# A change to a kernel

A Trainium2 kernel in raw Bass. Each change is traced through the code before it is run; then its result is given, and at the end why.

## The inputs

From the reference program:

~~~python
D_MODEL = 1024
BATCH = 1
SEQ = 256
DEPTH = 2
HEAD_DIM = 64
MIX_WIDTH = D_MODEL
N_HEADS_A = (MIX_WIDTH // 2) // (2 * HEAD_DIM)
DV_A = 2 * HEAD_DIM
N_HEADS_B = (MIX_WIDTH // 2) // HEAD_DIM
DILATED_PATTERNS = ((128, 1), (512, 4), (2048, 16))
N_HEADS_C = (MIX_WIDTH // 2) // HEAD_DIM
MOBA_BLOCK = 256
MOBA_TOPK = 3
MOBA_Q_CHUNK = 16
N_HEADS_D = (MIX_WIDTH // 2) // HEAD_DIM
FORGET_BIAS_INIT = 4.0
Q_BLOCK = 128
NUM_BUCKETS = 32
MAX_DISTANCE = 128
N_BIAS_HEADS = max(N_HEADS_A + N_HEADS_B, N_HEADS_C)
D_FF = -(-8 * D_MODEL // (3 * 256)) * 256
LN_EPS = 1e-5
DEEPNORM_ALPHA = (2 * DEPTH) ** 0.25
DEEPNORM_BETA = (8 * DEPTH) ** -0.25
ATTN_SCALE = HEAD_DIM ** -0.5
AB_SIZES = [N_HEADS_A * 2 * HEAD_DIM, N_HEADS_A * 2 * HEAD_DIM, N_HEADS_A * DV_A,
            N_HEADS_B * HEAD_DIM, N_HEADS_B * HEAD_DIM, N_HEADS_B * HEAD_DIM]
CD_SIZES = [N_HEADS_C * HEAD_DIM] * 3 + [N_HEADS_D * HEAD_DIM] * 3 + [N_HEADS_D]
IN_AB = sum(AB_SIZES)
NA_KH = 8
def setup_inputs(seed=0):
    out = dict(first_inputs(seed))
    for name, value in second_inputs(seed + 1).items():
        if name != "x":
            out[name + "_2"] = value
    return out
def setup_inputs(seed=0):
    import zlib
    import numpy as np
    out = dict(_drawn_inputs(seed))
    spreads = {}
    factors = {'b_ada': 3.955,
     'diff_subln_g': 8.0,
     'forget_b': 32.056,
     'b_ada_2': 2.797,
     'norm_g_2': 8.0,
     'qk_norm_g_2': 8.0,
     'na_rpb_2': 8.0,
     'wa_sink_2': 8.0}
    for name, (base, spread) in spreads.items():
        noise = np.random.default_rng([zlib.crc32(name.encode()), seed]).standard_normal(out[name].shape)
        drawn = base * np.exp(spread * noise) if base else spread * noise
        out[name] = jnp.asarray(drawn.astype(out[name].dtype))
    for name, factor in factors.items():
        out[name] = (out[name] * factor).astype(out[name].dtype)
    return out
~~~

## The kernel

This version passes the check below. Parts that the changes do not touch are left out, as marked.

~~~python
from contextlib import ExitStack
import numpy as np
import concourse.bass as bass
from concourse import mybir
F32 = mybir.dt.float32
F32R = mybir.dt.float32r
ALU = mybir.AluOpType
ACT = mybir.ActivationFunctionType
AX = mybir.AxisListType
P = 128
D = 1024
NT = D // P
T = 256
DFF = 2816
NF = DFF // P
DEPTH = 2
HD = 64
CW = 256
KC = 8
PIECE = 2
SPLIT = 4
# ... lines 22 to 31 left out
AK = KC * CW // AW
AG = KC // AK
# ... lines 34 to 49 left out
    for kv in range(2):
# ... lines 51 to 87 left out
    def __init__(self, sem, credit=0):
        self.sem, self.total, self.credit = sem, credit, credit
    def take(self, n):
        at = self.total
        self.total += n
        return at
class At:
    def __init__(self, reg, u, unroll, n):
        self.reg, self.u, self.unroll, self.n = reg, u, unroll, n
    def __call__(self, f):
        first = f(self.u)
        if self.reg is None:
            return first
        steps = [f(self.u + self.unroll * k) for k in range(self.n)]
        by = steps[1] - steps[0]
        assert all(b - a == by for a, b in zip(steps, steps[1:])), steps
        return self.reg * by + first if by else first
def each(eng, lo, hi, unroll, body, chain=None, links=0):
    for s in range(lo, hi):
        body(At(None, s, 1, 1))
class Chain:
    def __init__(self, eng, sem):
        self.eng, self.sem, self.k, self.reg, self.per = eng, sem, 0, None, 0
# ... lines 111 to 119 left out
    def wait(self, k):
        self.eng.wait_ge(self.sem, self.reg * self.per + k if self.reg is not None else k)
    def link(self, ins):
        self.wait(self.mark(ins))
class Chunk:
    def __init__(self, n, kind, weight, k0, kt, c0, cw, order):
        self.n, self.kind, self.weight = n, kind, weight
        self.k0, self.kt, self.c0, self.cw, self.order = k0, kt, c0, cw, order
        self.pieces = []
class Piece:
    def __init__(self, g, chunk, k0, kt):
        self.g, self.chunk, self.k0, self.kt = g, chunk, k0, kt
class Stage:
    def __init__(self, kind, *, ada=None, bias=None, bias_in=None, chunks=None, diff=None,
                 first=None, gain=None, gain_b=None, gate=None, groups=None, h_wait=None, half=None, hidden=None,
                 hi=None, host=None, items=None, koff=None, ktile=None, last_ln=None, layer=None, hosted=None,
# ... lines 136 to 142 stand in the diff
        self.hi, self.host, self.items, self.koff, self.ktile = hi, host, items, koff, ktile
        self.last_ln, self.layer, self.hosted, self.mm, self.n = last_ln, layer, hosted, mm, n
        self.name, self.nblk, self.need, self.normed, self.o_wait, self.out = name, nblk, need, normed, o_wait, out
        self.pairs, self.q_in, self.qoff, self.qtile, self.ready = pairs, q_in, qoff, qtile, ready
        self.rmm, self.ro, self.root, self.rows, self.sums, self.scale = rmm, ro, root, rows, sums, scale
# ... lines 148 to 154 stand in the diff
class Item:
    def __init__(self, what, chunk, grp, host, n):
        self.what, self.chunk, self.grp, self.host, self.n = what, chunk, grp, host, n
class Rows:
    def __init__(self, chunks, host, grp):
        self.chunks, self.host, self.grp = chunks, host, grp
class Half:
    def __init__(self, n, p, qt, nb, q, k, qoff, koff, vblk, vcol, vw, vrow, bias, sink, diff, out):
        self.n, self.p, self.qt, self.nb, self.q, self.k = n, p, qt, nb, q, k
        self.qoff, self.koff, self.vblk, self.vcol, self.vw, self.vrow = qoff, koff, vblk, vcol, vw, vrow
# ... lines 165 to 167 left out
class Step:
    def __init__(self, g, u, host, gg, ug):
        self.g, self.u, self.host, self.gg, self.ug = g, u, host, gg, ug
# ... lines 171 to 174 left out
def _build(nc, ctx, a, c, out):
# ... lines 176 to 180 left out
    HH = sb("H_hi", [P, NT, 2 * T], F32R)
    HL = sb("H_lo", [P, NT, 2 * T], F32R)
    RAWS = sb("raw_weights", [P, RAW, KC * CW])
    WH = sb("weight_hi", [P, SPLIT, PIECE * CW], F32R)
    WL = sb("weight_lo", [P, SPLIT, PIECE * CW], F32R)
# ... lines 186 to 222 left out
    AH = region("hidden_hi", [P, NF, 2 * T], F32R)
    AL = region("hidden_lo", [P, NF, 2 * T], F32R)
# ... lines 225 to 264 left out
    BANK = [ctx.enter_context(nc.psum_tensor(f"bank{b}", [P, 512], F32)) for b in range(8)]
    PAIR = [(BANK[0], BANK[1]), (BANK[2], BANK[3])]
# ... lines 267 to 273 left out
    lo_done = (sem("lo_done_even"), sem("lo_done_odd"))
# ... lines 275 to 295 left out
    qn_sq, qn_sums, qn_root = Tally(sem("qknorm_sq")), Tally(sem("qknorm_sums")), Tally(sem("qknorm_root"))
# ... lines 297 to 301 left out
    second = Tally(sem("second_map_scaled"))
# ... lines 303 to 309 left out
    CHUNKS, PIECES, GROUPS, ADA = [], [], [], []
# ... lines 311 to 314 left out
    def chunk(kind, w, k0, kt, c0, cw=CW, order=None):
        ch = Chunk(len(CHUNKS), kind, w, k0, kt, c0, cw, order)
# ... lines 317 to 332 left out
    ADA_CHUNKS = [24, 24, 36, 36]
    def vectors(ch):
        m, at = ch.order
        return 1 if m < 2 or (m == 3 and at * AW >= 5 * D) else 2
    def ada_chunk():
        m, k = ada_at["m"], ada_at["c"]
        ch = chunk("a", view(W["ada"][m]), AK * (k % AG), AK, AW * (k // AG), AW, order=(m, k // AG))
        ADA.append(ch)
        ada_at["c"] += 1
        if ada_at["c"] == ADA_CHUNKS[m]:
            ada_at.update(m=m + 1, c=0)
        return ch
    PLAN = []
# ... lines 346 to 362 left out
    def item_tiles(it):
        kind = it.what[0]
        return [12] if kind == "kv" else [(0 if kind == "q" else 8) + it.what[1] + j for j in range(2)] \
            if kind in "qk" else []
    def add(kind, **k):
        now = dict(h_wait=h_ready.total, o_wait=o_done.total, x=x_ready.total,
                   bias_in=bias_in.total, last_ln=False)
        PLAN.append(Stage(kind, **{**now, **k}))
        return PLAN[-1]
    def ada_run(n):
        add("ada", chunks=[ada_chunk() for _ in range(n)], hosted=len(ADA))
    def need(ada, last):
        n = sum(ADA_CHUNKS[:ada]) + D // CW * (last + 1)
        assert n <= len(ADA), (n, len(ADA))
        return n // AG
    def mod(kind, ada, shift, scale, n, gain=None, gain_b=None, last_ln=False):
        s = add(kind, ada=ada, shift=shift, scale=scale, n=n, gain=gain, gain_b=gain_b, last_ln=last_ln,
                need=None if last_ln else need(ada, max(shift, scale)))
        if kind != "mod":
# ... lines 382 to 384 left out
            if kind == "ln":
                s.mean, s.cen = mean_mm.take(1), centred.take(8)
        if kind == "ln":
            s.x_out = x_ready.take(1)
        if not last_ln:
            s.src = mod_src.take(8) if kind != "mod" else None
            s.hi, s.t2, s.h = (t.take(8) for t in (mod_hi, mod_t2, h_ready))
    def ffn(w_in, w_out, n, ada, gate, half, hosted, first):
# ... lines 393 to 400 stand in the diff
            ready=act_ready.take(11), host=host)
        groups = []
        for m in range(4):
            cs = [chunk("g", view(w_out), k, min(KC, NF - k), CW * m) for k in range(0, NF, KC)]
            groups.append(Rows(chunks=cs, host=ada_chunk() if steps[-1].host and m < 3 else None,
                               grp=group("dve")))
        add("proj", n=n, groups=groups, ada=ada, gate=gate, half=half, hidden=True, first=first,
            ready=act_ready.total, x_out=x_ready.take(1),
            need=need(ada, gate))
    def w_out(w, n, ada, gate, first, hosted):
        groups = [Rows(chunks=[chunk("g", view(w), 0, KC, CW * m)], host=ada_chunk() if m < hosted else None,
                       grp=group("dve")) for m in range(4)]
        all_hosted = len(ADA) if ada == 3 else None
        add("proj", hosted=all_hosted, n=n, groups=groups, ada=ada, gate=gate, half=False, hidden=False, first=first,
            ready=o_done.total, x_out=x_ready.take(1),
            need=need(ada, gate))
    def qkv(w, items, n, hosted, q_n, layer):
        st = add("qkv", n=n, items=[], ready=h_ready.total, first=n == T, layer=layer)
        for c0, what in items:
            if what[0] == "forget":
# ... lines 421 to 427 stand in the diff
        if layer >= 2:
            st.sq, st.sums, st.root, st.rstd = qn_sq.take(13), qn_sums.take(13), qn_root.take(4), qn_rstd.take(4)
            st.rows = {t: q_n if t < 8 else n for t in range(13)}
            st.mm, st.take = {}, {}
            for at in sorted(QK_AT):
                for what in QK_AT[at]:
                    if what[0] in ("spread", "rope", "dup"):
                        st.mm[what], st.take[what] = qn_mm.take(1), qn_read.take(1)
            st.bias_in = bias_in.total + 16 * 34
        st.hosted = len(ADA)
        state.update(q_in=st.done, normed=None, hosted=st.hosted)
    def heads(qtile, ktile, vcol, out, bias, sink=None, diff=False, nblk=lambda qt: 4, qoff=0, koff=0, vblk=0,
              vrow=640, vw=P):
        return [Half(n=0, p=p, qt=qt, nb=nblk(qt), q=qtile(p), k=ktile(p), qoff=qoff, koff=koff, vblk=vblk,
                     vcol=vcol(p), vw=vw, vrow=vrow, bias=bias and (lambda hh, p=p, qt=qt: bias(p, hh, qt)),
                     sink=None if sink is None else sink(p), diff=diff, out=out(p))
                for p in range(4) for qt in range(2)]
    def attention(halves, sub=None):
        s = add("attn", halves=halves, sub=sub, **state)
        s.bias_in = bias_in.total
        for n, h in enumerate(halves):
# ... lines 449 to 451 left out
            h.sk = sink_done.take(2) if h.sink is not None else None
            h.pb = probs.take(h.units)
            h.second = second.take(1) if h.diff else None
            h.pv = pv_done.take(1)
            h.o = o_done.take(1) if h.qt else o_done.total
        for n, h in enumerate(halves):
            h.tu, h.cp = turned.take(h.slots), copied.take(h.slots)
            if sub and n == sub[1]:
                s.sub_cp = copied.take(2)
        at = 0
        for h in halves:
            h.pt = at
            at += h.slots
    def causal_heads(q, k, vcol, out_tile, bias, diff=False):
# ... lines 466 to 486 left out
    qkv(a["w_in_cd"][0],
# ... lines 488 to 490 left out
    add("bias", what="t5", rows=(12, 8), take=bias_in.take(16 * 9))
    attention(causal_heads(0, 0, 0, 0, t5(lambda p, hh: 2 * p + hh))
              + causal_heads(4, 4, 512, 4, lambda p, hh, qt: CAUSAL[:, T - P * (qt + 1):T]))
    FORGET = PLAN[-1].halves[8:]
    w_out(a["w_o"][1], T, 1, 2, True, 3)
    mod("ln", 1, 3, 4, T, gain=16, gain_b=48)
    ffn(a["w_ffn_in"][1], a["w_ffn_out"][1], T, 1, 5, False, True, True)
    mod("ln", 1, 0, 0, T, gain=24, gain_b=56, last_ln=True)
    for l in range(DEPTH):
        last = l == DEPTH - 1
        n = 2 * T
        mod("rms", 2 + l, 0, 1, n, gain=64 + 24 * l)
        ffn(a["w_ffn_up_2"][l, 0], a["w_ffn_down_2"][l, 0], n, 2 + l, 2, True, True, False)
        mod("rms", 2 + l, 3, 4, n, gain=64 + 24 * l + 8)
        qkv(a["w_in_2"][l],
            [(1024, ("k", 0)), (2048, ("kv",)), (1280, ("k", 2)), (512, ("q", 4)), (768, ("q", 6)), (0, ("q", 0)),
             (256, ("q", 2)), (1536, ("v", 0)), (1792, ("v", 256))], n, 2 if last else 5, T if last else n, 2 + l)
        add("bias", what="na", layer=l, take=bias_in.take(16 * 34))
        state["normed"] = qn_read.total
        halves = heads(lambda p: p, lambda p: p, lambda p: P * p, lambda p: p,
                       lambda p, hh, qt: BT[:, 512 * (2 * p + hh) + T * qt:512 * (2 * p + hh) + T * qt + T])
        halves += heads(lambda p: 4 + p, lambda p: 5 + p // 2, lambda p: 512 + HD * (p // 2), lambda p: 4 + p,
                        lambda p, hh, qt: WINDOW[:, qt, :], sink=lambda p: 8 * l + 2 * p, vw=HD)
        if not last:
            one = dict(nblk=lambda qt: 2, qoff=T, koff=T, vblk=2, bias=None)
            halves += heads(lambda p: p, lambda p: p, lambda p: P * p, lambda p: p, **one)
            halves += heads(lambda p: 4 + p, lambda p: 5 + p // 2, lambda p: 512 + HD * (p // 2), lambda p: 4 + p,
                            sink=lambda p: 8 * l + 2 * p, vw=HD, **one)
        attention(halves)
        n2 = T if last else 2 * T
        w_out(a["w_out_2"][l], n2, 2 + l, 5, False, 4)
        mod("rms", 2 + l, 6, 7, n2, gain=64 + 24 * l + 16)
# ... lines 523 to 528 stand in the diff
        eng.wait_ge(landed[f(at.u).n % RAW], at(lambda s: 16 * (f(s).n // RAW + 1)))
    def wait_split(eng, at, f):
        eng.wait_ge(lo_done[f(at.u).g % 2], at(lambda s: f(s).g // 2 + 1))
    def split_low(eng, at, f):
        p = f(at.u)
        ch = p.chunk
# ... lines 535 to 539 left out
    def ahead(at, f, split, late):
        p = f(at.u)
        if p.g + SPLIT >= len(PIECES):
            return
        if PIECES[p.g + SPLIT].chunk.n - p.chunk.n > RAW:
            late.append(p.g + SPLIT)
        else:
            split(at, lambda s: PIECES[f(s).g + SPLIT])
    def wait_slot(eng, at, f):
        if f(at.u).n < RAW:
            return
        before = lambda s: CHUNKS[f(s).n - RAW]
        if before(at.u).kind == "g":
            wait_split(eng, at, lambda s: before(s).pieces[-2])
            if at.reg is not None:
                eng.sem_inc(sp_waited, 1)
            wait_split(eng, at, lambda s: before(s).pieces[-1])
        else:
            eng.wait_ge(ada_used, at(lambda s: before(s).raw_order + 1))
        if at.reg is not None:
            eng.sem_inc(sp_waited, 1)
    def unroll(s):
        return 4 if s.host else 2
# ... lines 563 to 568 left out
    def _(sp):
        def load(at, f):
            ch = f(at.u)
            wait_slot(sp, at, f)
            src = ch.weight[:, ch.k0:ch.k0 + ch.kt, bass.ds(at(lambda s: f(s).c0), ch.cw)]
            sp.dma_start(raw_ap(ch.n, ch.kt, ch.cw), src).then_inc(landed[ch.n % RAW], 16)
        def load_one(ch):
            load(At(None, 0, 1, 1), lambda s: ch)
# ... lines 577 to 585 stand in the diff
            step(At(None, 10, 1, 1))
        def bias(s, part, parts):
            if part == 0:
                sp.wait_ge(skew_out, 48)
                sp.wait_ge(region_free, 1)
                sp.wait_ge(h_ready.sem, s.h_wait)
                if s.what == "na":
                    sp.wait_ge(na_out, 16)
            if s.what == "t5":
# ... lines 595 to 600 left out
            else:
                tiles, row = [], NA_ROWS * NA_WIDTH
                for q in range(4):
                    half, qt = q % 2, q // 2
                    for h in range(NA_H):
                        src = bass.AP(na_dram.tensor, (s.layer * NA_H + h) * row + (3 - q) * NA_WIDTH + 63,
# ... lines 607 to 609 left out
                if part == 0:
# ... lines 611 to 614 left out
            for dst, src in tiles[len(tiles) * part // parts:len(tiles) * (part + 1) // parts]:
                sp.dma_start(dst, src).then_inc(bias_in.sem, 16)
        for s, after in zip(PLAN, PLAN[1:] + [None]):
            if s.kind == "ada":
# ... lines 619 to 641 left out
    def _(pool):
# ... lines 643 to 680 left out
        def ffn_in(s):
            def step(at):
                t = at(lambda k: 2 * k)
                pool.wait_ge(act_hi.sem, at(lambda k: s.hi + k + 1))
                pool.tensor_tensor(AL[:, bass.ds(t, 2), 0:s.n], T2[:, :, 0:s.n],
                                   AH[:, bass.ds(t, 2), 0:s.n].bitcast(F32), ALU.subtract
                                   ).then_inc(act_ready.sem, 1)
            each(pool, 0, 10, unroll(s), step)
            step(At(None, 10, 1, 1))
        for s in PLAN:
# ... lines 691 to 701 left out
            elif s.kind == "attn":
                if s.sub:
# ... lines 704 to 707 left out
    def _(pe):
        closed, one = {"at": 0}, At(None, 0, 1, 1)
        def mm(o, w, x, start, stop):
            return pe.matmul(o, w, x, start=start, stop=stop, skip_group_check=True)
        def product(o, kt, wh, wl, xh, xl, start, stop):
            mm(o, wh, xh, start, False)
            mm(o, wh, xl, False, False)
            return mm(o, wl, xh, False, stop)
        def ada(at, f):
            close(f(at.u).raw_order)
# ... lines 718 to 721 left out
        def sum_rows(g):
            nv = vectors(ADA[AG * g])
# ... lines 724 to 728 left out
                    ins = mm(B_ADA[:, j * nv + v:j * nv + v + 1],
                             ACC[:, g % 2, v, j * P:(j + 1) * P], ones[:, 0:1], True, True)
            ins.then_inc(ada_sum, 1)
        def wait_bank(at, f):
            g = f(at.u)
# ... lines 734 to 742 stand in the diff
                for k in range(pc.kt):
                    kk = k_base + pc.k0 + k
                    if ready:
                        ready(kk)
                    for j in range(width):
                        ins = product(PAIR[grp.n % 2][j][:, 0:n], kk, wh[:, k, j * P:(j + 1) * P],
                                      wl[:, k, j * P:(j + 1) * P], xh[:, kk, 0:n], xl[:, kk, 0:n],
                                      kk == 0, kk == kt_all - 1)
                    if left:
                        ins = left(wh, wl, k, kk)
                ins.then_inc(piece_used.sem, 1)
                if hook:
                    hook(i)
        def tokens(ch, grp, n, col, cw, bank_of, at_col):
            def part(wh, wl, k, kk):
                for tt in range(n // P):
                    o = bank_of(tt)[:, at_col(tt):at_col(tt) + cw]
                    first = kk == 0 and at_col(tt) == 0
                    h, lo = HH[:, kk, tt * P:(tt + 1) * P], HL[:, kk, tt * P:(tt + 1) * P]
                    mm(o, h, wh[:, k, col:col + cw], first, False)
                    mm(o, h, wl[:, k, col:col + cw], False, False)
                    ins = mm(o, lo, wh[:, k, col:col + cw], False, kk == KC - 1)
                return ins
            return part
        def modulated(last):
            return lambda kk: pe.wait_ge(h_ready.sem, last - NT + kk + 1)
        def qk_norm(s, i, j):
            for what in QK_AT.get((i, j), ()):
                kind, t = what
                if kind == "sums":
                    if t:
                        pe.wait_ge(qn_root.sem, s.root + t)
                    for k, tile in enumerate(ROUNDS[t]):
                        pe.wait_ge(qn_sq.sem, s.sq + ROUND_END[t] - len(ROUNDS[t]) + k + 1)
# ... lines 777 to 779 left out
                elif kind in ("spread", "rope", "dup"):
                    pe.wait_ge(qn_read.sem, s.take[what] - 1)
                    o = B_T[s.take[what] % 2]
                    if kind == "spread":
                        (r, k), w = place(t), s.rows[t]
                        pe.wait_ge(spread_in, 16 * 5 * (s.layer - 1))
# ... lines 786 to 788 left out
                    elif kind == "rope":
                        pe.wait_ge(qn_read.sem, s.take["spread", t] + 1)
                        ins = mm(o[:, 0:T], rotate[:, :], qk_tile(t)[:, 0:T], True, True)
                    else:
                        pe.wait_ge(qn_read.sem, s.take["rope", 12] + 1)
                        ins = mm(o[:, :], dup[t][:, :], KB[:, 4, :], True, True)
                    ins.then_inc(qn_mm.sem, 1)
# ... lines 796 to 802 stand in the diff
                    for k in range(KC):
                        ins = product(B_STAT[0:8, 0:T], k, FH[:, k, :], FL[:, k, :], HH[:, k, 0:T], HL[:, k, 0:T],
# ... lines 805 to 833 stand in the diff
        def proj(s, norm):
            xh, xl, kt = (AH, AL, NF) if s.hidden else (HH, HL, NT)
            if not s.hidden:
                pe.wait_ge(o_done.sem, s.ready)
            def hidden(kk):
                if kk % 2 == 0:
                    pe.wait_ge(act_ready.sem, s.ready - NF // 2 + kk // 2 + 1)
            def two(at):
                for b in range(2):
                    grp = lambda k: s.groups[2 * k + b]
                    wait_bank(at, lambda k: grp(k).grp)
                    for j in range(len(grp(0).chunks)):
                        features(at, lambda k: grp(k).chunks[j], grp(at.u).grp, kt, KC * j, xh, xl, s.n,
                                 ready=hidden if s.hidden and at.u == 0 and b == 0 else None)
                    if grp(at.u).host:
                        ada(at, lambda k: grp(k).host)
                    if b or at.u:
                        sums(norm, 2 * at.u + b - 1, s.groups[2 * at.u + b - 1].grp.done)
            for k in range(2):
                two(At(None, k, 1, 1))
            if s.hosted:
                close(s.hosted)
        def setup():
# ... lines 857 to 866 left out
            for i, b in enumerate(TURN_BANKS):
# ... lines 868 to 902 left out
        def attn(s):
# ... lines 904 to 961 left out
            pe.wait_ge(ada_out, s.hosted // AG)
# ... lines 963 to 981 left out
        for before, s, after in zip([None] + PLAN, PLAN, PLAN[1:] + [None]):
# ... lines 983 to 1001 left out
    def _(act):
        chain = Chain(act, act_chain)
        late = list(range(SPLIT))
        one = At(None, 0, 1, 1)
        def split(at, f):
            p = f(at.u)
            ch = p.chunk
            wait_landed(act, at, lambda s: f(s).chunk)
# ... lines 1010 to 1055 left out
        def squares(s, m, done):
            if s.kind == "rms":
# ... lines 1058 to 1060 left out
        def stats(s, before):
            act.wait_ge(x_ready.sem, s.x)
            for t in range(6 if s.kind == "rms" and before.kind == "proj" else 0, NT):
                if s.kind == "ln":
# ... lines 1065 to 1067 left out
            bank, eps = (B_T[0], EPS[:, 0:1]) if s.kind == "ln" else (B_STAT, EPS[:, 1:2])
            act.activation(RB[:, 0:s.n], bank[:, 0:s.n], ACT.Sqrt, bias=eps, scale=1.0 / D).then_inc(rstd_sq.sem, 1)
        def modulate(s):
            act.wait_ge(ada_out, s.need)
            ad = AD[s.ada]
            def tile(at):
                par, t = at.u % 2, at(lambda k: k)
                if s.kind != "mod":
                    act.wait_ge(mod_src.sem, at(lambda k: s.src + k + 1))
                wait_apart(act, h_ready.sem, at(lambda k: s.h + k - 1), act_waited)
                for v in range(s.n // T):
                    cols = slice(v * T, v * T + T)
                    src = T1[:, par, cols] if s.kind == "rms" else \
                        X[:, bass.ds(t, 1), cols].rearrange("p o n -> p (o n)")
                    sc = GS[:, bass.ds(t, 1), v] if s.kind == "rms" else ad[:, bass.ds(at(lambda k: 8 * s.scale + k), 1), v]
# ... lines 1083 to 1088 stand in the diff
            for j, t in enumerate(item_tiles(it)):
                (r, k), w = place(t), s.rows[t]
                if r:
                    act.wait_ge(qn_sums.sem, s.sums + ROUND_END[r - 1])
                act.activation(SQUARES[k][:, 0:w], pair[j][:, 0:w], ACT.Square).then_inc(qn_sq.sem, 1)
        def qk_roots(s, i, j):
# ... lines 1095 to 1100 left out
                    act.activation(RB[rows, :], B_STAT[rows, :], ACT.Sqrt, bias=EPS[rows, 1:2], scale=1.0 / HD
                                   ).then_inc(qn_root.sem, 1)
        def qkv(s):
            if s.layer == 0:
                act.wait_ge(skew_out, 48)
            for i, it in enumerate(s.items):
# ... lines 1107 to 1113 stand in the diff
                used(one, lambda _: it.chunk.pieces[-1])
                pair, kind, n = PAIR[it.grp.n % 2], it.what[0], it.n
                if kind in "qk":
                    dst, t = (QB if kind == "q" else KB), it.what[1]
                    for j in range(2):
                        ins = act.activation(dst[:, t + j, 0:n], pair[j][:, 0:n], ACT.Copy,
                                             scale=-SCALE if s.first and kind == "q" else 1.0)
                elif kind == "v":
                    row = D if s.first else 640
                    v = VB[:, 0:n // P * row].rearrange("p (b n) -> p b n", n=row)
                    for j in range(n // T):
                        ins = act.activation(v[:, 2 * j:2 * j + 2, it.what[1]:it.what[1] + CW],
                                             pair[j][:, :].rearrange("p (b n) -> p b n", b=2), ACT.Copy)
                else:
                    v = VB[:, :].rearrange("p (b n) -> p b n", n=640)
                    act.activation(KB[:, 4, :], pair[0][:, :], ACT.Copy)
                    ins = act.activation(v[:, :, 512:640], pair[1][:, :].rearrange("p (b n) -> p b n", b=4),
                                         ACT.Copy)
                if s.layer >= 2:
                    qk_squares(s, it)
                ins.then_inc(ev_act.sem, 1)
        def ffn_in(s):
            n = s.n
            def hidden_hi(at):
                t = at(lambda k: 2 * k)
                wait_apart(act, act32.sem, at(lambda k: s.a32 + k + 1), act_waited)
# ... lines 1140 to 1146 stand in the diff
                act.activation(T1[:, 0, 0:n], PAIR[gg.n % 2][0][:, 0:n], ACT.Silu)
# ... lines 1148 to 1154 stand in the diff
            step(At(None, 10, 1, 1))
        def proj(s, norm):
            for m, g in enumerate(s.groups):
                for ch in g.chunks:
                    for p in ch.pieces:
                        ahead(one, lambda _: p, split, late)
                    if m and ch is g.chunks[0]:
                        squares(norm, m - 1, s.groups[m - 1].grp.done)
# ... lines 1163 to 1168 left out
        def attn(s):
            hs = s.halves
            def exp(h):
                first = 2 * (h.n % 2)
                act.wait_ge(nmax.sem, h.mx + 1)
                if h.sink is not None:
# ... lines 1175 to 1178 left out
                for hh in range(2) if h.sink is not None else ():
                    act.activation(ES[:, first + hh:first + hh + 1], SINK[:, h.sink + hh:h.sink + hh + 1], ACT.Exp,
                                   bias=NM[:, first + hh:first + hh + 1]).then_inc(sink_done.sem, 1)
                for hh in range(2):
                    j, nk = first + hh, P * h.nb
# ... lines 1184 to 1219 left out
        for before, s, after in zip([None] + PLAN, PLAN, PLAN[1:] + [None]):
# ... lines 1221 to 1242 left out
    def _(dve):
        chain = Chain(dve, dve_chain)
        late = list(range(SPLIT))
        closed = {"read": 0, "acc": [0, 0]}
        one = At(None, 0, 1, 1)
        def split(at, f):
            split_low(dve, at, f)
        def flush():
            while late:
                g = late.pop(0)
                split(one, lambda _: PIECES[g])
        def used(at, f):
            dve.wait_ge(piece_used.sem, at(lambda s: f(s).g + SPLIT + 1))
        def ada(at, f, part=0, parts=1):
            ch = f(at.u)
            g, first = ch.raw_order // AG, ch.raw_order % AG * AK
            if part == 0:
                if first and g > closed["read"]:
                    close(ch.raw_order)
                wait_landed(dve, at, f)
                if first == 0 and g >= 2:
                    dve.wait_ge(ada_sum, g - 1)
            w, nv = raw_ap(ch.n, AK, AW), vectors(ch)
            for k in range(AK * part // parts, AK * (part + 1) // parts):
                for v in range(nv):
                    acc = ACC[:, g % 2, v, :]
                    i = first + k if ch.order[0] < 2 else 8 + 2 * (first + k) + v
                    if first + k == 0:
                        ins = dve.tensor_scalar(acc, w[:, k, :], SILU_C[:, i:i + 1], None, ALU.mult)
                    else:
                        chain.wait(closed["acc"][v])
                        ins = dve.scalar_tensor_tensor(out=acc, in0=w[:, k, :], scalar=SILU_C[:, i:i + 1], in1=acc,
                                                       op0=ALU.mult, op1=ALU.add)
                    closed["acc"][v] = chain.mark(ins)
# ... lines 1277 to 1282 stand in the diff
                ahead(at, lambda k: f(k).pieces[i], split, late)
                if host:
                    ada(at, host, i, n)
                if hook:
                    hook(i)
# ... lines 1288 to 1291 left out
        def columns(g):
            m, at = ADA[AG * g].order
            nv, n = vectors(ADA[AG * g]), AW // P
# ... lines 1295 to 1345 left out
        def norm(s):
            n, ad = s.n, AD[s.ada]
            rms = s.kind == "rms"
# ... lines 1349 to 1352 left out
            if s.kind == "ln":
# ... lines 1354 to 1358 left out
            if s.kind != "mod":
                dve.wait_ge(rstd_sq.sem, s.rstd + 1)
                chain.link(dve.reciprocal(RB[:, 0:n], RB[:, 0:n]))
            linked = s.kind == "ln"
            def tile(at):
                par, t = at.u % 2, at(lambda k: k)
                x = flat(X[:, bass.ds(t, 1), 0:n])
                if s.kind != "mod":
# ... lines 1367 to 1369 left out
                    if rms:
# ... lines 1371 to 1379 left out
                    dve.wait_ge(mod_src.sem, at(lambda k: s.src + k + 1))
                for v in range(n // T):
                    cols = slice(v * T, v * T + T)
                    src = T1[:, par, cols] if rms else flat(X[:, bass.ds(t, 1), cols])
                    sc = GS[:, bass.ds(t, 1), v] if rms else ad[:, bass.ds(at(lambda k: 8 * s.scale + k), 1), v]
# ... lines 1385 to 1398 stand in the diff
                pair = PAIR[s.steps[at.u].ug.n % 2]
                for j in range(2):
                    ins = dve.tensor_tensor(T2[:, j, 0:n], T1[:, j, 0:n], pair[j][:, 0:n], ALU.mult)
                ins.then_inc(act32.sem, 1)
                dve.wait_ge(act32.sem, at(lambda k: s.a32 + k + 1))
                dve.sem_inc(ev_dve.sem, 1)
            each(dve, 0, 11, 2, step)
            if s.hosted:
                close(s.hosted)
        def proj(s):
            n, ad = s.n, AD[s.ada]
            dve.wait_ge(ada_out, s.need)
            for m, g in enumerate(s.groups):
                for ch in g.chunks:
                    ahead_of(one, lambda _: ch, (lambda _: g.host) if g.host and ch is g.chunks[-1] else None)
                used(one, lambda _: g.chunks[-1].pieces[-1])
                pair = PAIR[g.grp.n % 2]
# ... lines 1416 to 1418 left out
                if s.first:
                    for j in range(2):
                        t = 2 * m + j
                        ins = dve.tensor_scalar(T2[:, j, 0:n], pair[j][:, 0:n], ad[:, 8 * s.gate + t, :], None, ALU.mult)
# ... lines 1423 to 1425 left out
                else:
                    for j in range(2):
                        t = 2 * m + j
                        for v in range(n // T):
                            cols = slice(v * T, v * T + T)
                            gate = GS[:, t, v:v + 1] if s.half else ad[:, 8 * s.gate + t, v:v + 1]
                            ins = dve.scalar_tensor_tensor(out=X[:, t, cols], in0=pair[j][:, cols], scalar=gate,
                                                           in1=X[:, t, cols], op0=ALU.mult, op1=ALU.add)
                chain.link(ins)
                dve.sem_inc(g.grp.tally.sem, 1)
# ... lines 1436 to 1461 left out
        def qk_norm(s, i, j):
            for what in QK_AT.get((i, j), ()):
# ... lines 1464 to 1474 left out
                elif kind != "sums":
                    o = B_T[s.take[what] % 2]
                    dve.wait_ge(qn_mm.sem, s.mm[what] + 1)
# ... lines 1478 to 1490 left out
        def attn(s):
            dve.wait_ge(bias_in.sem, s.bias_in)
            hs = s.halves
            def maxima(h):
                first, nk = 2 * (h.n % 2), P * h.nb
# ... lines 1496 to 1520 left out
            def row_scale(h):
                both = slice(2 * (h.n % 2), 2 * (h.n % 2) + 2)
# ... lines 1523 to 1527 left out
                first, nk = 2 * (h.n % 2), P * h.nb
                if h.diff:
                    p1 = PR[:, first + 1, 0:nk]
                    dve.tensor_scalar(p1, p1, RI[:, first + 1:first + 2], LAM[:, 4:5], ALU.mult, ALU.mult
                                      ).then_inc(second.sem, 1)
# ... lines 1533 to 1537 left out
            def join(h):
                first, nk = 2 * (h.n % 2), P * h.nb
                dve.wait_ge(second.sem, h.second + 1)
                dve.scalar_tensor_tensor(out=PR[:, first, 0:nk], in0=PR[:, first, 0:nk], scalar=RI[:, first:first + 1],
                                         in1=PR[:, first + 1, 0:nk], op0=ALU.mult, op1=ALU.add).then_inc(probs.sem, 1)
            def take(h, pair):
# ... lines 1544 to 1547 left out
                else:
                    hi, lo = HH[:, h.out, h.qoff:h.qoff + T], HL[:, h.out, h.qoff:h.qoff + T]
# ... lines 1550 to 1553 left out
            for i, h in enumerate(hs):
# ... lines 1555 to 1561 left out
                if s.sub and i == s.sub[2]:
                    sub_norm()
            take(hs[-1], (len(hs) - 1) // 2)
        for s in PLAN:
            if s.kind == "setup":
                setup()
            elif s.kind == "ada":
                for ch in s.chunks:
                    ada(one, lambda _, ch=ch: ch)
                    if ch is s.chunks[3]:
                        lambdas()
                close(s.hosted)
                flush()
            elif s.kind in ("mod", "ln", "rms"):
                if s.need:
                    dve.wait_ge(ada_out, s.need)
                norm(s)
            elif s.kind == "qkv":
                for i, it in enumerate(s.items):
# ... lines 1581 to 1586 stand in the diff
                    close(s.hosted)
            elif s.kind == "ffn_in":
                ffn_in(s)
            elif s.kind == "proj":
                proj(s)
            elif s.kind == "attn":
                attn(s)
            elif s.kind == "finish":
# ... lines 1595 to 1600 left out
def kernel(**inputs):
# ... lines 1602 to 1609 left out
    for name, v in shape_constants().items():
# ... lines 1611 to 1617 left out
~~~

## The check

Each version is built for the chip and then run in the instruction-level simulator with its race detector on. The run must end, and the outputs must be finite and agree with the reference within bounds. A version can fail by a data race, a semaphore race, a deadlock, NaN or inf, wrong values, a read of memory that it has not written, or a refusal by the build. The simulator fills memory that was never written with NaN and refuses most reads of bytes that still belong to an earlier tile.

## Change 1, to the kernel above

~~~diff
--- before.py
+++ after.py
@@ -136,7 +136,7 @@
                  mm=None, n=None, name=None, nblk=None, need=None, normed=None, o_wait=None, out=None, pairs=None,
                  q_in=None, qoff=None, qtile=None, ready=None, rmm=None, ro=None, root=None, rows=None, sums=None, scale=None,
                  shift=None, silu=None, sink=None, sq=None, steps=None, take=None, unroll=None, vblk=None,
-                 vcol=None, vrow=None, vw=None, what=None, x=None, x_out=None, a32=None, halves=None, sub=None):
+                 vcol=None, vrow=None, vw=None, what=None, lead=None, x=None, x_out=None, a32=None, halves=None, sub=None):
         self.kind, self.ada, self.bias, self.bias_in = kind, ada, bias, bias_in
         self.chunks, self.diff, self.first, self.gain, self.gain_b = chunks, diff, first, gain, gain_b
         self.gate, self.groups, self.h_wait, self.half, self.hidden = gate, groups, h_wait, half, hidden
@@ -148,7 +148,7 @@
         self.shift, self.silu, self.sink, self.sq, self.steps = shift, silu, sink, sq, steps
         self.take, self.unroll, self.vblk, self.vcol, self.vrow = take, unroll, vblk, vcol, vrow
         self.vw, self.what, self.x, self.x_out, self.a32 = vw, what, x, x_out, a32
-        self.halves, self.sub = halves, sub
+        self.halves, self.sub, self.lead = halves, sub, lead
 class Group:
     def __init__(self, n, tally, done):
         self.n, self.tally, self.done = n, tally, done
@@ -393,8 +393,9 @@
         steps, host = [], hosted
         for s in range(NF // 2):
             g = chunk("g", view(w_in), 0, KC, CW * s)
-            a1 = ada_chunk() if host and len(ADA) < sum(ADA_CHUNKS) else None
+            a1 = ada_chunk() if s and host and len(ADA) < sum(ADA_CHUNKS) else None
             u = chunk("g", view(w_in), 0, KC, DFF + CW * s)
+            a1 = ada_chunk() if s == 0 and host and len(ADA) < sum(ADA_CHUNKS) else a1
             steps.append(Step(g=g, u=u, host=a1, gg=group("act"), ug=group("dve")))
         done = len(ADA) if steps[-1].host is None and host else None
         add("ffn_in", hosted=done, n=n, steps=steps, silu=silu_g.take(11), a32=act32.take(11), hi=act_hi.take(11),
@@ -421,7 +422,7 @@
                 st.items.append(Item(what=what, chunk=None, grp=None, host=None, n=n))
             else:
                 ch = chunk("g", view(w), 0, KC, c0)
-                host = ada_chunk() if len(st.items) < hosted else None
+                host = ada_chunk() if 0 < len(st.items) <= hosted else None
                 st.items.append(Item(what=what, chunk=ch, grp=group("act"), host=host,
                                      n=q_n if what[0] == "q" else n))
         st.done = ev_act.total
@@ -523,6 +524,17 @@
         ffn(a["w_ffn_up_2"][l, 1], a["w_ffn_down_2"][l, 1], n2, 2 + l, 8, True, True, False)
     add("finish")
     assert len(ADA) == sum(ADA_CHUNKS), len(ADA)
+    for s, after in zip(PLAN, PLAN[1:]):
+        if after.kind in ("ffn_in", "qkv") and s.kind in ("mod", "ln", "rms"):
+            s.lead = (after.steps[0].g, after.steps[0].u) if after.kind == "ffn_in" else \
+                (after.items[0].chunk, after.items[1].chunk)
+            at = s.lead[0].pieces[0].g
+            PIECES[at:at + 8] = [c.pieces[i] for i in range(4) for c in s.lead]
+    for k, p in enumerate(PIECES):
+        p.g = k
+    def lead_split(s, t, split_next):
+        if s.lead and t >= 3 and t < 7:
+            split_next(s.lead[t % 2 ^ 1].pieces[(t - 3) // 2])
     def raw_ap(n, kt, cw):
         return RAWS[:, n % RAW, 0:kt * cw].rearrange("p (t n) -> p t n", t=kt)
     def wait_landed(eng, at, f):
@@ -577,9 +589,12 @@
         def ffn_in(s):
             def step(at):
                 load(at, lambda k: s.steps[k].g)
+                if at.u == 0:
+                    load(at, lambda k: s.steps[k].u)
                 if s.steps[at.u].host:
                     load(at, lambda k: s.steps[k].host)
-                load(at, lambda k: s.steps[k].u)
+                if at.u:
+                    load(at, lambda k: s.steps[k].u)
             step(At(None, 0, 1, 1))
             step(At(None, 1, 1, 1))
             each(sp, 2, 10, unroll(s), step)
@@ -734,9 +749,11 @@
             if g.n >= 2:
                 before = lambda s: GROUPS[f(s).n - 2]
                 pe.wait_ge(before(at.u).tally.sem, at(lambda s: before(s).done))
-        def features(at, f, grp, kt_all, k_base, xh, xl, n, width=2, left=None, ready=None, hook=None):
+        def features(at, f, grp, kt_all, k_base, xh, xl, n, width=2, left=None, ready=None, hook=None, only=None):
             ch = f(at.u)
             for i, pc in enumerate(ch.pieces):
+                if only is not None and i != only:
+                    continue
                 wait_split(pe, at, lambda s: f(s).pieces[i])
                 wh = WH[:, pc.g % SPLIT, :].rearrange("p (t n) -> p t n", n=CW)
                 wl = WL[:, pc.g % SPLIT, :].rearrange("p (t n) -> p t n", n=CW)
@@ -796,7 +813,6 @@
         def qkv(s):
             for i, it in enumerate(s.items):
                 ch, grp = it.chunk, it.grp
-                ready = modulated(s.ready) if it is s.items[0] else None
                 hook = (lambda j: qk_norm(s, i, j)) if s.layer >= 2 else None
                 if it.what[0] == "forget":
                     pe.wait_ge(fg_lo, 1)
@@ -805,29 +821,51 @@
                                       k == 0, k == KC - 1)
                     ins.then_inc(fg_mm, 1)
                     continue
+                pair = PAIR[grp.n % 2]
+                if i < 2:
+                    wait_bank(one, lambda _: grp)
+                    if i == 0:
+                        continue
+                    both = s.items[0:2]
+                    for k in range(KC // PIECE):
+                        for m, b in enumerate(both):
+                            part = tokens(b.chunk, b.grp, s.n, P, P, lambda tt: PAIR[b.grp.n % 2][1], lambda tt: P * tt) \
+                                if b.what[0] == "kv" else None
+                            features(one, lambda _: b.chunk, b.grp, KC, 0, HH, HL, b.n, 1 if part else 2, part,
+                                     ready=modulated(s.ready) if m == 0 else None, only=k)
+                    if it.host:
+                        ada(one, lambda _: it.host)
+                    continue
                 wait_bank(one, lambda _: grp)
-                pair = PAIR[grp.n % 2]
+                if s.layer >= 2:
+                    pe.wait_ge(qn_sq.sem, s.sq + sum(len(item_tiles(b)) for b in s.items[:i - 1]))
                 if it.what[0] == "v":
                     part = tokens(ch, grp, s.n, 0, CW, lambda tt: pair[tt // 2], lambda tt: CW * (tt % 2))
                     features(one, lambda _: ch, grp, KC, 0, HH, HL, s.n, 0, part, hook=hook)
-                elif it.what[0] == "kv":
-                    part = tokens(ch, grp, s.n, P, P, lambda tt: pair[1], lambda tt: P * tt)
-                    features(one, lambda _: ch, grp, KC, 0, HH, HL, s.n, 1, part, ready=ready, hook=hook)
                 else:
-                    features(one, lambda _: ch, grp, KC, 0, HH, HL, it.n, ready=ready, hook=hook)
+                    features(one, lambda _: ch, grp, KC, 0, HH, HL, it.n, hook=hook)
                 if it.host:
                     ada(one, lambda _: it.host)
             if s.hosted:
                 close(s.hosted)
         def ffn_in(s):
-            def step(at, ready=None):
+            def first(at, ready):
+                st = s.steps[at.u]
                 wait_bank(at, lambda k: s.steps[k].gg)
-                features(at, lambda k: s.steps[k].g, s.steps[at.u].gg, KC, 0, HH, HL, s.n, ready=ready)
+                wait_bank(at, lambda k: s.steps[k].ug)
+                for k in range(KC // PIECE):
+                    features(at, lambda k: s.steps[k].g, st.gg, KC, 0, HH, HL, s.n, ready=ready, only=k)
+                    features(at, lambda k: s.steps[k].u, st.ug, KC, 0, HH, HL, s.n, only=k)
+                if st.host:
+                    ada(at, lambda k: s.steps[k].host)
+            def step(at):
+                wait_bank(at, lambda k: s.steps[k].gg)
+                features(at, lambda k: s.steps[k].g, s.steps[at.u].gg, KC, 0, HH, HL, s.n)
                 if s.steps[at.u].host:
                     ada(at, lambda k: s.steps[k].host)
                 wait_bank(at, lambda k: s.steps[k].ug)
                 features(at, lambda k: s.steps[k].u, s.steps[at.u].ug, KC, 0, HH, HL, s.n)
-            step(At(None, 0, 1, 1), modulated(s.h_wait))
+            first(At(None, 0, 1, 1), modulated(s.h_wait))
             each(pe, 1, 11, unroll(s), step)
             if s.hosted:
                 close(s.hosted)
@@ -1083,6 +1121,7 @@
                     sh = ad[:, bass.ds(at(lambda k: 8 * s.shift + k), 1), v]
                     ins = act.activation(T2[:, par, cols], src, ACT.Identity, bias=sh, scale=sc)
                 ins.then_inc(mod_t2.sem, 1)
+                lead_split(s, t, lambda p: ahead(one, lambda _: p, split, late))
             each(act, 0, 8, 2, tile)
         def qk_squares(s, it):
             pair = PAIR[it.grp.n % 2]
@@ -1107,7 +1146,10 @@
                 if it.what[0] == "forget":
                     forget_logs()
                     continue
-                for j, p in enumerate(it.chunk.pieces):
+                if i == 0:
+                    for p in [b.chunk.pieces[j] for j in (2, 3) for b in s.items[0:2]]:
+                        ahead(one, lambda _: p, split, late)
+                for j, p in enumerate(it.chunk.pieces) if i > 1 else ():
                     ahead(one, lambda _: p, split, late)
                     if s.layer >= 2:
                         qk_roots(s, i, j)
@@ -1140,7 +1182,11 @@
                 act.activation(AH[:, bass.ds(t, 2), 0:n], T2[:, :, 0:n], ACT.Copy).then_inc(act_hi.sem, 1)
             def step(at):
                 gg = s.steps[at.u].gg
-                for i in range(KC // PIECE):
+                if at.u == 0:
+                    for i in (2, 3):
+                        ahead(at, lambda k: s.steps[k].g.pieces[i], split, late)
+                        ahead(at, lambda k: s.steps[k].u.pieces[i], split, late)
+                for i in range(KC // PIECE) if at.u else ():
                     ahead(at, lambda k: s.steps[k].g.pieces[i], split, late)
                 used(at, lambda k: s.steps[k].g.pieces[-1])
                 act.wait_ge(act32.sem, at(lambda k: s.a32 + k))
@@ -1148,7 +1194,7 @@
                 act.activation(T1[:, 1, 0:n], PAIR[gg.n % 2][1][:, 0:n], ACT.Silu).then_inc(silu_g.sem, 1)
                 act.wait_ge(silu_g.sem, at(lambda k: s.silu + k + 1))
                 act.sem_inc(ev_act.sem, 1)
-                for i in range(KC // PIECE):
+                for i in range(KC // PIECE) if at.u else ():
                     ahead(at, lambda k: s.steps[k].u.pieces[i], split, late)
                 hidden_hi(at)
             each(act, 0, 10, unroll(s), step)
@@ -1277,6 +1323,12 @@
             if part == parts - 1:
                 chain.wait(closed["acc"][nv - 1])
                 dve.sem_inc(ada_used, 1)
+        def lead_rest(first, second, host):
+            for i in (2, 3):
+                for ch in (first, second):
+                    ahead(one, lambda _: ch.pieces[i], split, late)
+                    if host:
+                        ada(one, lambda _: host, 2 * i - 4 + (ch is second), 4)
         def ahead_of(at, f, host=None, hook=None):
             n = len(f(at.u).pieces)
             for i in range(n):
@@ -1385,14 +1437,18 @@
                     sh = ad[:, bass.ds(at(lambda k: 8 * s.shift + k), 1), v]
                     ins = dve.tensor_scalar(flat(HH[:, bass.ds(t, 1), cols]), src, sc, sh, ALU.mult, ALU.add)
                 ins.then_inc(mod_hi.sem, 1)
+                lead_split(s, t, lambda p: ahead(one, lambda _: p, split, late))
             each(dve, 0, 8, 2, tile, chain if linked else None, 2)
             if s.kind == "ln":
                 dve.drain().then_inc(x_ready.sem, 1)
         def ffn_in(s):
             n = s.n
             def step(at):
-                ahead_of(at, lambda k: s.steps[k].g, (lambda k: s.steps[k].host) if s.steps[at.u].host else None)
-                ahead_of(at, lambda k: s.steps[k].u)
+                if at.u == 0:
+                    lead_rest(s.steps[0].g, s.steps[0].u, s.steps[0].host)
+                else:
+                    ahead_of(at, lambda k: s.steps[k].g, (lambda k: s.steps[k].host) if s.steps[at.u].host else None)
+                    ahead_of(at, lambda k: s.steps[k].u)
                 used(at, lambda k: s.steps[k].u.pieces[-1])
                 dve.wait_ge(silu_g.sem, at(lambda k: s.silu + k + 1))
                 dve.wait_ge(act_ready.sem, at(lambda k: s.ready + k))
@@ -1581,6 +1637,10 @@
                     if it.what[0] == "forget":
                         forget_cum()
                         continue
+                    if i == 1:
+                        lead_rest(s.items[0].chunk, it.chunk, it.host)
+                    if i < 2:
+                        continue
                     ahead_of(one, lambda _: it.chunk, (lambda _: it.host) if it.host else None,
                              (lambda j: qk_norm(s, i, j)) if s.layer >= 2 else None)
                 if s.hosted:
~~~

### Trace

1. The hunks, in order.
- `Stage` gains `lead`.
- `ffn`: in step 0 the hosted ada chunk is created after `u`; chunk numbers and `RAWS` slots shift.
- `qkv` plan: hosts move from items 0..hosted-1 to items 1..hosted.
- After `PLAN`: the 8 pieces of the two lead chunks are interleaved in `PIECES`, `p.g` is renumbered, `lead_split` is added; `WH`/`WL` slots, `lo_done`, `piece_used`.
- SP `ffn_in`: step 0 loads g, u, host.
- PE `features`: `only`.
- PE `qkv`: items 0 and 1 run interleaved without hooks; new wait on `qn_sq`.
- PE `ffn_in`: `first` interleaves g and u in both `PAIR`s.
- ScalarE and VectorE norm tiles call `lead_split`.
- ScalarE `qkv`/`ffn_in` and VectorE `lead_rest`: remaining lead `ahead` calls.

2. Renumbering. With the first lead piece at G, `KC // PIECE` = 4 pieces each: g0=G, u0=G+1, g1=G+2, u1=G+3, g2=G+4, u2=G+5, g3=G+6, u3=G+7. Are the 8 contiguous? Ada chunks are read as `raw_ap(ch.n, AK, AW)` and released through `ada_used`, not `wait_split`; whether they own pieces is in left-out lines. After the change the host is created after both leads anyway, so the slice holds exactly these pieces.

3. Split order. `lead_split` for t=3: `lead[3%2^1]` = `lead[0]`, piece 0; t=4: `lead[1]`, piece 0; t=5: g1; t=6: u1. `ahead` splits g+4: G+4..G+7. The stage then calls `ahead` on g2, u2, g3, u3: G+8..G+11. Every piece is covered once, ascending, on both engines. `t` is an int because `each` passes `reg=None`.

4. Do the lead splits inside the norm deadlock? Splitting G+4 reuses slot G%4, so it depends on PE finishing g0, which holds kk=0,1 and waits `h_ready >= last - NT + kk + 1`, tiles 0 and 1. It is issued after tile 3. G+5 needs u0, same tiles. G+6 at t=5 needs g1, tiles 2 and 3; G+7 at t=6 needs u1. ScalarE at tile t already waits `h_ready >= s.h + t - 1`, tiles up to t-2. The producer of `h_ready` needs `mod_hi` and `mod_t2` of tile 3, both issued before the split at t=5. PE also needs both `wait_bank`s, which belong to groups of earlier stages, evacuated before the norm on those queues. No cycle.

5. The `late` list. `ahead` defers when chunk distance exceeds `RAW`. From lead piece to target: u2→G+9 lies in chunk n+3 (g=n, u=n+1, host=n+2, next g=n+3); from g2 the distance is 3, against 2 before. The value of `RAW` is left out. If `RAW` were 2, G+8 and G+10 would be deferred; the printed lines do not settle this. Loading chunk n+3 with `RAW` = 3 needs g's pieces[-2], [-1] (G+4, G+6) split, done in the norm.

6. `wait_slot` on a lead chunk. It waits pieces[-2] and pieces[-1]. For g these are G+4 and G+6, the same parity, so one `lo_done`; g0 and g1 share that parity too, so the wait for G+6 implies all four, if each semaphore counts in order. For u all four are the other parity. The count `g // 2 + 1` remains unique per parity. The raw slot is released correctly.

7. `used` waits `piece_used >= g + SPLIT + 1`. PE increments once per piece in renumbered order: g0,u0,...,u3. ScalarE waits for g3 (G+6) before its `Silu` reads of the gg pair; u3 goes into the other pair, different banks. VectorE waits for u3. Bank and count agree.

8. SP order. Step 0 loads g, u, host, matching creation order. The `qkv` loads are left out; per-item chunk then host still matches creation. Host counts: layer 2 has 9 items, hosted 5 gives items 1..5; hosted 2 gives 1..2. `st.items` includes a forget item; its position in the first-half call is left out. The assert on `len(ADA)` still sees the same count.

9. `lead_rest` ada parts: `2*i - 4 + (ch is second)` gives 0,1,2,3 of 4, as `ahead_of` did. PE calls `ada` once per host, after the interleave. The order of ada chunks is unchanged.

10. PSUM groups for k0 and kv. Item 0 uses one pair, kv uses the other: `width` 1 into `[0]`, tokens into `[1]` with `first` only at kk=0, column 0. The lambda binds `b` while used inside the same trip. Four banks, each with one start flag; interleaving across banks clears nothing foreign. `ready` for m=0 covers kk of piece k, and m=1 reads the same `HH` tiles afterwards, behind that wait.

11. Removed hooks. PE, ScalarE and VectorE all drop `qk_norm`/`qk_roots` at (0,j) and (1,j). If `QK_AT` held a key with i < 2, its increments would vanish and later counts would stall. Its contents are left out. Round 0 "sums" needs squares; item 0 gives tiles 8, 9 only after item 0 ends, so (0,j) cannot hold work; (1,j) could.

12. The new `qn_sq` wait. ScalarE's `ev_act` increment sits on the copy `ins`, issued before `qk_squares`, which reads the same pair later. So `wait_bank` alone does not cover the squares. For i=2: `s.items[:1]` is k0, 2 tiles, wait `s.sq + 2`; item 2 reuses item 0's pair. For i=3: k0 and kv, `s.sq + 3`. i=4: adds k2, 5. Last item i=8: items[:7] total 2+1+2+2+2+2+2 = 13, matching `take(13)`. Each wait covers item i-2's squares. Can it deadlock? ScalarE's squares for tile with r>0 wait `qn_sums >= s.sums + ROUND_END[r-1]`, which PE produces in hooks. Squares of item i-2 must need only sums from hooks of items below i. ScalarE issues those squares before item i-1's `ahead` calls, which split pieces of item i; so PE could not start item i without them even before. The changed case is item 2: its pieces G+8..G+11 are split at i=0, before the squares, which is what the new wait closes. Item 3's pieces are split at i=2, after item 1's squares were issued. No new cycle follows.

13. ScalarE at i=0 runs four `ahead`s before `used`: splitting G+11 needs PE past u3, which needs only G+7 and `h_ready` complete, both from the norm. Loading item 2's chunk (n+3 with host) depends on splits already issued or on earlier ada use. In step 0 of `ffn_in`, chunk n+3 precedes any need for host n+2's release; VectorE's `ada` part 0 follows the split of G+8, and with `RAW` ≥ 2 loading n+3 never waits on host n+2. Closed.

14. VectorE `qkv`: i=0 does nothing, i=1 calls `lead_rest`; the split order matches ScalarE's. The last-layer `last_ln` norm is followed by "rms", so `lead` stays None there.

15. Weighing. No fault follows from the printed lines. Open points are `RAW`, `QK_AT` keys at i=1, and the forget item's place, all left out. The riskiest new access is PE overwriting item 0's pair at item 2 while ScalarE's `Square` reads it; `pe.wait_ge(qn_sq.sem, s.sq + sum(...s.items[:i - 1]))` closes it. The forecast is a pass, with a deadlock as the next possibility.

Verdict before the run: it passes the check (chance of passing: 66 in 100).

### Result

The version passed the check.

## Why change 1 passed

A near version failed with a data race:

~~~text
PsumBankConflict: PSUM bank conflict (core 0): PE WRITE(bank0) and the earlier Activation READ(bank0) both use PSUM bank 0, partitions 0-31, and nothing orders them: the earlier instruction is Activation instruction #928 and engine PE is only synchronized with Activation instructions through #927.
Prior Instruction I-21057 : ACT Activation out=[dt.float32@tmp1_set:[[1024, 128], [1, 512]]] in=[dt.float32@bank0_set:[[512, 128], [1, 512]], 0, 1, 0] func=ActivationFunctionType.Square  update:S[qknorm_sq]++1
[cut]
~~~

From that version to this one:

~~~diff
--- before.py
+++ after.py
@@ -838,4 +838,6 @@
                     continue
                 wait_bank(one, lambda _: grp)
+                if s.layer >= 2:
+                    pe.wait_ge(qn_sq.sem, s.sq + sum(len(item_tiles(b)) for b in s.items[:i - 1]))
                 if it.what[0] == "v":
                     part = tokens(ch, grp, s.n, 0, CW, lambda tt: pair[tt // 2], lambda tt: CW * (tt % 2))
~~~

The weak place is a `qkv` stage with `s.layer >= 2`. ScalarE's `ins.then_inc(ev_act.sem, 1)` sits on the last copy out of the pair, while `qk_squares(s, it)` reads that pair afterwards. So `wait_bank` does not cover the `Square` reads.

In the starting kernel ScalarE split the pieces of item i while handling item i-1, after the squares of item i-2. PE's `wait_split` likely ordered those reads there; the body of ScalarE's `split` is left out. The change moves the splits for item 2 ahead of item 0's squares: the four `ahead` calls at `i == 0` cover its four pieces, while the four in the norm cover the last two pieces of items 0 and 1. The line `pe.wait_ge(qn_sq.sem, s.sq + sum(...s.items[:i - 1]))` restores the order. It waits `s.sq + 2` at item 2 and `s.sq + 13` at item 8.

The near version lacks it. The message names a `Square` reading bank0 and updating `qknorm_sq` as Activation #928, with PE synchronized only through #927. The PE write is cut; it is likely item 2's first matmul. The rule comes from the message and agrees with the Trainium skill, "PSUM — Partial Sum Buffer": two engines on one bank and quadrant need a semaphore. No chip run is shown.

The trace in hindsight. Step 12 decided it: it found that `ev_act` is incremented before `qk_squares` and that the `qn_sq` wait covers item i-2's squares (2, 3, 5, 7, 9, 11, 13). Steps 2, 5, 8 and 11 rested on left-out lines, and steps 4 and 6 on the unprinted split bodies. The pass settles, for the simulator only, the doubts on `RAW`, on `QK_AT` keys at i < 2 and on the forget item's place: none caused a deadlock or a failed assert.

To carry over. When weight splits or other gating work are moved earlier in an engine's queue, list the PSUM reads that used to precede them, and check that PE's next write to that bank is still ordered after the last reader's completion, not only after an earlier copy's.
